# A change to a kernel

A Trainium2 kernel in raw Bass. Each change is traced through the code before it is run; then its result is given, and at the end why.

## The inputs

From the reference program:

~~~python
D_MODEL = 1024
BATCH = 1
SEQ = 512
DEPTH = 1
GRID_W = 64
NA_HEADS = 8
NA_HEAD_DIM = 64
NA_WIDTH = NA_HEADS * NA_HEAD_DIM
NA_WIN_ROWS = 8
NA_WIN_COLS = 16
DIFF_HEADS = 4
DIFF_HEAD_DIM = 64
DIFF_V_DIM = 2 * DIFF_HEAD_DIM
DIFF_QK = DIFF_HEADS * 2 * DIFF_HEAD_DIM
DIFF_WIDTH = DIFF_HEADS * DIFF_V_DIM
MIX_WIDTH = NA_WIDTH + DIFF_WIDTH
IN_WIDTH = 3 * NA_WIDTH + 2 * DIFF_QK + DIFF_WIDTH
IN_SPLITS = (NA_WIDTH, 2 * NA_WIDTH, 3 * NA_WIDTH, 3 * NA_WIDTH + DIFF_QK, 3 * NA_WIDTH + 2 * DIFF_QK)
ATTN_BLOCK = 128
T5_BUCKETS = 32
T5_MAX_DIST = 128
PEER_HEADS = 8
PEER_NKEYS = 128
PEER_N = PEER_NKEYS * PEER_NKEYS
PEER_DKEY = 256
PEER_TOPK = 16
PEER_CHUNK = 128
LN_EPS = 1e-5
DN_ALPHA = (2.0 * DEPTH) ** 0.25
DN_BETA = (8.0 * DEPTH) ** -0.25
NEG_BIG = -1e30
kernel_name = "hybrid_natten_diffattn_peer_encoder"
_drawn_inputs = setup_inputs
def setup_inputs(seed: int = 0) -> dict:
    key = jax.random.key(seed)
    ks = jax.random.split(key, 24)
    nrm = jax.random.normal
    f32 = jnp.float32
    d = D_MODEL
    return {
        "x": nrm(ks[0], (BATCH, SEQ, d), f32),
        "c": nrm(ks[1], (BATCH, d), f32),
        "w_ada": nrm(ks[2], (DEPTH, d, 6 * d), f32) * (0.2 * d ** -0.5),
        "b_ada": nrm(ks[3], (DEPTH, 6 * d), f32) * 0.01,
        "w_in": nrm(ks[4], (DEPTH, d, IN_WIDTH), f32) * d ** -0.5,
        "w_out": nrm(ks[5], (DEPTH, MIX_WIDTH, d), f32) * (MIX_WIDTH ** -0.5 * DN_BETA),
        "na_rpb": nrm(ks[6], (DEPTH, NA_HEADS, 2 * NA_WIN_ROWS - 1, 2 * NA_WIN_COLS - 1), f32) * 0.1,
        "t5_bias": nrm(ks[7], (T5_BUCKETS, DIFF_HEADS), f32) * 0.1,
        "lambda_q1": nrm(ks[8], (DEPTH, DIFF_HEAD_DIM), f32) * 0.1,
        "lambda_k1": nrm(ks[9], (DEPTH, DIFF_HEAD_DIM), f32) * 0.1,
        "lambda_q2": nrm(ks[10], (DEPTH, DIFF_HEAD_DIM), f32) * 0.1,
        "lambda_k2": nrm(ks[11], (DEPTH, DIFF_HEAD_DIM), f32) * 0.1,
        "diff_subln": 1.0 + 0.02 * nrm(ks[12], (DEPTH, DIFF_V_DIM), f32),
        "ln1_g": 1.0 + 0.02 * nrm(ks[13], (DEPTH, d), f32),
        "ln1_b": 0.02 * nrm(ks[14], (DEPTH, d), f32),
        "w_query": nrm(ks[15], (DEPTH, d, PEER_HEADS * PEER_DKEY), f32) * d ** -0.5,
        "sub_keys": nrm(ks[16], (DEPTH, 2, PEER_NKEYS, PEER_DKEY // 2), f32) * (PEER_DKEY // 2) ** -0.5,
        "expert_down": nrm(ks[17], (DEPTH, PEER_N, d), f32) * d ** -0.5,
        "expert_up": nrm(ks[18], (DEPTH, PEER_N, d), f32) * DN_BETA,
        "ln2_g": 1.0 + 0.02 * nrm(ks[19], (DEPTH, d), f32),
        "ln2_b": 0.02 * nrm(ks[20], (DEPTH, d), f32),
    }
def setup_inputs(seed=0):
    import zlib
    import numpy as np
    out = dict(_drawn_inputs(seed))
    spreads = {}
    factors = {'na_rpb': 2.71,
     'lambda_k1': 4.971,
     'lambda_q2': 5.427,
     'diff_subln': 2.797,
     'ln2_g': 2.835,
     'ln2_b': 2.949}
    for name, (base, spread) in spreads.items():
        noise = np.random.default_rng([zlib.crc32(name.encode()), seed]).standard_normal(out[name].shape)
        drawn = base * np.exp(spread * noise) if base else spread * noise
        out[name] = __import__('jax').numpy.asarray(drawn.astype(out[name].dtype))
    for name, factor in factors.items():
        out[name] = (out[name] * factor).astype(out[name].dtype)
    return out
~~~

## The kernel

This version passes the check below. Parts that the changes do not touch are left out, as marked.

~~~python
import math
from contextlib import ExitStack
import numpy as np
import concourse.bass as bass
from concourse import mybir
F32 = mybir.dt.float32
U32 = mybir.dt.uint32
ALU = mybir.AluOpType
ACT = mybir.ActivationFunctionType
AX_X = mybir.AxisListType.X
P = 128
D = 1024
SEQ = 512
TILES = SEQ // P
KB = D // P
HALF = 512
GRID_W = 64
GRID_H = SEQ // GRID_W
NA_HEADS, DH = 8, 64
# ... lines 20 to 23 left out
PEER_HEADS, NKEYS, TOPK = 8, 128, 16
# ... lines 25 to 31 left out
WSLOTS = 5
# ... lines 33 to 36 left out
    STREAM += [("proj", _i), ("ada", ADA_FIRST + _i)]
STREAM += [("ada", i) for i in range(ADA_FIRST + IN_CHUNKS, ADA_CHUNKS)]
CHUNKS = len(STREAM)
ATT = [(t, h) for t in range(TILES) for h in range(NA_HEADS + DIFF_HEADS)]
NA_BIAS_SLOT = [0, 1]
T5_SLOT = 2
# ... lines 43 to 48 stand in the diff
    g = [("na_table", (j,)) for j in range(8)]
    g += [("t5_line", (h, s)) for h in range(DIFF_HEADS) for s in range(2)]
    g += [("keys_t", ())]
    for n, (kind, i) in enumerate(STREAM):
        g += [(kind, (n, i, b)) for b in range(4 if kind == "proj" else 1)]
        if n == ADA_FIRST - 1:
            g += [("h_t", (t, s)) for t in range(TILES) for s in range(2)]
# ... lines 56 to 70 left out
GROUPS = phase_a_groups()
INDEX = {g: i for i, g in enumerate(GROUPS)}
# ... lines 73 to 75 left out
    return on_dve, sum((GROUPS[i][0] in ON_DVE) == on_dve for i in range(g + 1))
LAST_PROJ = INDEX[("proj", (STREAM.index(("proj", IN_CHUNKS - 1)), IN_CHUNKS - 1, 3))]
LAST_ADA = INDEX[("ada", (CHUNKS - 1, ADA_CHUNKS - 1, 0))]
EVAC = [evacuated(g) for g in range(len(GROUPS))]
MAPS_BEFORE = [sum(maps_of(b) for b in range(a)) for a in range(len(ATT) + 1)]
DIFFS_BEFORE = [sum(maps_of(b) == 2 for b in range(a)) for a in range(len(ATT) + 1)]
def build(nc, x, c, w_ada, b_ada, w_in, w_out, na_rpb, t5_bias, lambda_q1, lambda_k1, lambda_q2,
          lambda_k2, diff_subln, ln1_g, ln1_b, w_query, sub_keys, expert_down, expert_up,
          ln2_g, ln2_b, na_place, t5_place, out):
    ctx = ExitStack()
    with ctx:
        def sb(name, shape, dt=F32):
            return ctx.enter_context(nc.sbuf_tensor(name, shape, dt))
# ... lines 89 to 106 stand in the diff
        mixed = region_h[:, :].rearrange("p (t d) -> p t d", t=TILES)
        t5_stage = region_h[:, :].rearrange("p (h j) -> p h j", h=DIFF_HEADS)
        ln2_rows = mods[:, 1:3, :]
        u_cur = mods[:, 0, :]
        qk_t = region_qw[:, 0:16 * HALF].rearrange("p (b s) -> p b s", s=HALF)
        na_stage = region_qw[:, 0:4096]
        t5_place_sb = region_qw[0:T5_BUCKETS, 4096:4096 + D]
        rpb_t = region_qw[0:T5_BUCKETS, 5120:5120 + NA_HEADS * RPB_R]
        t5_lhs = region_qw[0:T5_BUCKETS, 5248:5248 + DIFF_HEADS]
# ... lines 116 to 129 stand in the diff
        x_norm = region_v
        ada_sum = misc[:, 0:1024].rearrange("p (r n) -> p r n", r=2)
        ones = misc[:, 3072:3200]
# ... lines 133 to 139 stand in the diff
        best_v = misc[:, 2368:2384]
        top_if = misc[:, 2560:2592].rearrange("p (a k) -> p a k", a=2)
        best_jf = misc[:, 2592:2624].rearrange("p (a k) -> p a k", a=2)
# ... lines 143 to 159 stand in the diff
        row_sum = small[:, 22:28]
        row_inv = small[:, 28:34]
        mean_var = small[:, 34:36]
        var4 = small[:, 36:40]
        rstd4 = small[:, 40:44]
        neg_half = small[:, 44:48]
        neg_lambda = small[:, 48:49]
# ... lines 167 to 173 stand in the diff
        t5_scr = nc.dram_tensor("t5_scr", [DIFF_HEADS * P * (D + 1)], F32, kind="Internal")
        tables_in = sem("tables_in")
        rpb_in = sem("rpb_in")
        x_in = sem("x_in")
        rows_in = sem("rows_in")
        mods_in = [sem(f"mods_in{i}") for i in range(2)]
        w_in_slot = [sem(f"w_in_slot{i}") for i in range(WSLOTS)]
        pe_group = sem("pe_group")
        act_evac = sem("act_evac")
# ... lines 183 to 190 left out
        ln2_in = sem("ln2_in")
# ... lines 192 to 195 left out
        dve_step = sem("dve_step")
        pool_step = sem("pool_step")
        var_ready = sem("var_ready")
        rstd_ready = sem("rstd_ready")
        h_ready = sem("h_ready")
        exp_done = sem("exp_done")
        diff_done = sem("diff_done")
        mixed_ready = sem("mixed_ready")
        u_ready = sem("u_ready")
# ... lines 205 to 221 stand in the diff
        tile_summed = sem("tile_summed")
        sum_read = sem("sum_read")
        var2_ready = sem("var2_ready")
        sqrt_done = sem("sqrt_done")
        y_ready = sem("y_ready")
        stored = sem("stored")
        y_free = sem("y_free")
        slots_total = TILES * PEER_HEADS * TOPK
        first_attention = INDEX[("scores", (0, 0))]
        block = ctx.enter_context(nc.Block())
        @block.sync
        def _(sp):
# ... lines 234 to 246 left out
            def chunk_used(n):
# ... lines 248 to 250 left out
                else:
                    sp.wait_ge(pe_group, INDEX[("proj", (n, i, 3))] + 1)
            def load_chunk(n):
# ... lines 254 to 257 left out
                sp.dma_start(w_slot[n % WSLOTS], src.rearrange("(k p) n -> p k n", p=P))\
                  .then_inc(w_in_slot[n % WSLOTS], 16)
            for n in range(WSLOTS):
                load_chunk(n)
            sp.wait_ge(pe_group, INDEX[("na_table", (7,))] + 1)
            sp.dma_start(mods[:, :, :], b_ada[0, 2 * D:6 * D].partition_broadcast(P)
                         .rearrange("p (a d) -> p a d", a=4)).then_inc(mods_in[1], 16)
            sp.wait_ge(act_evac, EVAC[INDEX[("na_table", (7,))]][1])
# ... lines 266 to 269 left out
            sp.wait_ge(act_evac, EVAC[INDEX[("t5_line", (DIFF_HEADS - 1, 1))]][1])
# ... lines 271 to 274 left out
            def load_na_bias(t):
                for half in range(2):
                    r = 2 * t + half
                    sp.dma_start(w_flat[NA_BIAS_SLOT[t % 2]][64 * half:64 * half + 64, :].rearrange("p (h s) -> p h s", h=NA_HEADS),
                                 bass.AP(na_scr, (WIN_ROWS - 1 - r) * GRID_W,
                                         [[NA_HEADS * RPB_R * GRID_W, GRID_W], [RPB_R * GRID_W, NA_HEADS],
                                          [1, SEQ]])).then_inc(na_bias_in[t % 2], 16)
# ... lines 282 to 292 left out
            for i, slot in enumerate(OUT_SLOT):
                sp.dma_start(w_slot[slot], w_out[0, :, i * HALF:(i + 1) * HALF]
                             .rearrange("(k p) n -> p k n", p=P)).then_inc(w_in_slot[slot], 16)
            for t in range(2, TILES):
                a = (t - 2) * len(ATT) // TILES + NA_HEADS - 1
                sp.wait_ge(dve_evac, EVAC[INDEX[("scores", (a, 0))]][1])
                load_na_bias(t)
            sp.wait_ge(dve_evac, EVAC[INDEX[("values", (len(ATT) - 1,))]][1])
            for i, v in enumerate((ln1_g, ln1_b)):
                sp.dma_start(ln1_rows[:, i, :], v[0].partition_broadcast(P)).then_inc(ln1_in, 16)
            for i, slot in enumerate(QUERY_SLOT):
                if slot in OUT_SLOT:
                    sp.wait_ge(pe_group, INDEX[("out", (TILES - 1, 1))] + 1)
                sp.dma_start(w_slot[slot], w_query[0, :, i * HALF:(i + 1) * HALF]
                             .rearrange("(k p) n -> p k n", p=P)).then_inc(w_in_slot[slot], 16)
            sp.wait_ge(u_ready, TILES)
            for i, v in enumerate((ln2_g, ln2_b)):
                sp.dma_start(ln2_rows[:, i, :], v[0].partition_broadcast(P)).then_inc(ln2_in, 16)
            sp.sem_inc(y_free, 1)
            with sp.Fori(0, TILES) as t:
                sp.wait_ge(y_ready, t + 1)
                sp.dma_start(out[0, bass.ts(t, P), :], ln_tmp[:, 1, :]).then_inc(stored, 16)
                sp.wait_ge(stored, 16 * t + 16)
                sp.sem_inc(y_free, 1)
            sp.wait_ge(stored, 16 * TILES)
        @block.gpsimd
        def _(pool):
            steps = [0]
            def link(ins):
                steps[0] += 1
                ins.then_inc(pool_step, 1)
                pool.wait_ge(pool_step, steps[0])
            nc.gpsimd.memset(rpb_t, 1.0).then_inc(ones_set, 1)
            link(nc.gpsimd.memset(ident[:, :], 0.0))
            nc.gpsimd.affine_select(out=ident[:, :], in_=ident[:, :], compare_op=ALU.not_equal, fill=1.0,
                                    base=0, pattern=[[-1, P]], channel_multiplier=1).then_inc(consts, 1)
            nc.gpsimd.iota(iota16[:, :], [[1, TOPK]], base=0, channel_multiplier=0,
                           allow_small_or_imprecise_dtypes=True).then_inc(consts, 1)
            link(nc.gpsimd.memset(neg_half, -0.5))
            n = 0
            for width in [1] * TILES + [DIFF_HEADS] * TILES + [1] * (2 * TILES):
                pool.wait_ge(var_ready, n + 1)
                link(nc.gpsimd.tensor_scalar(var4[:, 0:width], var4[:, 0:width], LN_EPS, None, ALU.add))
# ... lines 336 to 365 stand in the diff
                last = None
                for i, (a, b) in enumerate(pairs):
                    last = nc.tensor.matmul(ps, a, b, start=(i == 0), stop=(i == len(pairs) - 1))
                return last
            pe.wait_ge(consts, 2)
            pe.wait_ge(tables_in, 80)
            pe.wait_ge(rpb_in, 16)
            for g, (kind, args) in enumerate(GROUPS):
                ps = bank[g % BANKS]
                if g >= BANKS:
                    on_dve, count = EVAC[g - BANKS]
                    pe.wait_ge(dve_evac if on_dve else act_evac, count)
# ... lines 378 to 398 left out
                elif kind == "proj":
                    n, which, b = args
                    if (which, b) == (0, 0):
                        pe.wait_ge(act_evac, EVAC[INDEX[("h_t", (TILES - 1, 1))]][1])
                    if b == 0:
                        pe.wait_ge(w_in_slot[n % WSLOTS], 16 * (n // WSLOTS + 1))
# ... lines 405 to 409 left out
                elif kind == "scores":
# ... lines 411 to 416 left out
                    if g == first_attention:
                        pe.wait_ge(act_evac, EVAC[LAST_PROJ][1])
# ... lines 419 to 429 left out
                elif kind == "values":
                    a, = args
                    t, h = ATT[a]
                    pe.wait_ge(act_evac, EVAC[INDEX[("probs_t", (a,))]][1])
# ... lines 434 to 441 left out
                elif kind == "out":
                    t, s = args
                    pe.wait_ge(act_evac, EVAC[INDEX[("mix_t", (t, 1))]][1])
# ... lines 445 to 447 left out
                elif kind == "u_t":
                    t, s = args
                    pe.wait_ge(u_ready, t + 1)
# ... lines 451 to 453 left out
                elif kind == "query":
                    t, b = args
                    slot = QUERY_SLOT[b]
                    if b == 0:
                        pe.wait_ge(act_evac, EVAC[INDEX[("u_t", (t, 1))]][1])
                    if t == 0:
                        pe.wait_ge(w_in_slot[slot], 16 * 5)
                    for i in range(4):
                        last = product(ps[:, i * P:(i + 1) * P],
                                       [(w_slot[slot][:, k, i * P:(i + 1) * P], u_t[:, k, :]) for k in range(KB)])
                elif kind == "key_scores":
                    t, b = args
                    pe.wait_ge(act_evac, EVAC[INDEX[("query", (t, b))]][1])
                    for i in range(4):
# ... lines 468 to 474 stand in the diff
                    nc.tensor.matmul(bank[s][:, :], zeros[:, 0:P], zeros, start=True, stop=False)
                with pe.Fori(0, PEER_HEADS // 2) as pair:
                    for k in range(2):
                        for j in range(TOPK):
                            at = (t * (PEER_HEADS // 2) + pair) * 2 * TOPK + k * TOPK + j
                            pe.wait_ge(diag_done, at + 1)
# ... lines 481 to 487 stand in the diff
                    last = nc.tensor.matmul(bank[s][:, :], zeros[:, 0:P], zeros, start=False, stop=True)
                last.then_inc(tile_summed, 1)
        @block.scalar
        def _(act):
            act.wait_ge(tables_in, 80)
            nc.scalar.activation(c_exp, c_col, ACT.Exp, scale=-1.0).then_inc(c_exp_done, 1)
            act.wait_ge(lam_sum, 2)
            nc.scalar.activation(lam, lam, ACT.Exp).then_inc(lam_exp, 1)
            for g, (kind, args) in enumerate(GROUPS):
                ps = bank[g % BANKS]
                if kind == "scores":
                    a, m = args
                    slot = (a % 3) * 2 + m
                    act.wait_ge(max_ready, MAPS_BEFORE[a] + m + 1)
                    nc.scalar.activation(probs[:, a % 3, m, :], probs[:, a % 3, m, :], ACT.Exp,
                                         bias=max_neg[:, slot:slot + 1],
                                         accum_out=row_sum[:, slot:slot + 1]).then_inc(exp_done, 1)
                if kind in ON_DVE:
                    continue
                act.wait_ge(pe_group, g + 1)
                scale = 1.0
# ... lines 509 to 524 left out
                elif kind == "proj":
# ... lines 526 to 530 left out
                    else:
                        dst = qk_t[:, (which // 3) * 8 + (which % 3) * 4 + b, :]
                        if which % 3 == 0:
                            scale = DH ** -0.5
# ... lines 535 to 540 left out
                elif kind == "u_t":
                    t, s = args
                    dst = u_t[:, 4 * s:4 * s + 4, :].rearrange("p k s -> p (k s)")
                elif kind == "query":
                    t, b = args
                    dst = query_t[:, 4 * b:4 * b + 4, :].rearrange("p k s -> p (k s)")
# ... lines 547 to 575 stand in the diff
            steps = [0]
            norms = [0]
            def link(ins):
                steps[0] += 1
                ins.then_inc(dve_step, 1)
                dve.wait_ge(dve_step, steps[0])
            def statistics(src):
                for s in range(2):
                    last = v.bn_stats(stats[:, s, :], src[:, s * HALF:(s + 1) * HALF])
# ... lines 585 to 589 left out
            def normalise(dst, src):
                statistics(src)
                v.tensor_copy(var4[:, 0:1], mean_var[:, 1:2]).then_inc(var_ready, 1)
# ... lines 593 to 596 left out
            v.tensor_copy(t5_rep, t5_lhs.unsqueeze(2).to_broadcast([T5_BUCKETS, DIFF_HEADS, P])).then_inc(c_ready, 2)
# ... lines 598 to 602 left out
            for i in range(2):
                v.tensor_tensor_reduce(out=lam_in[:, 2 * i, :], in0=lam_in[:, 2 * i, :], in1=lam_in[:, 2 * i + 1, :],
                                       scale=1.0, scalar=0.0, op0=ALU.mult, op1=ALU.add,
                                       accum_out=lam[:, i:i + 1]).then_inc(lam_sum, 1)
# ... lines 607 to 612 left out
            for g, (kind, args) in enumerate(GROUPS):
                ps = bank[g % BANKS]
                if kind == "ada":
                    at, n, _ = args
                    dve.wait_ge(w_in_slot[at % WSLOTS], 16 * (at // WSLOTS + 1))
# ... lines 618 to 627 left out
                    dve.wait_ge(pe_group, g + 1)
# ... lines 629 to 634 left out
                    v.scalar_tensor_tensor(out=dst, in0=ps[:, :], scalar=0.0 if part in (0, 3) else 1.0, in1=dst,
                                           op0=ALU.add, op1=ALU.add).then_inc(dve_evac, 1)
                elif kind == "h_t" and args[1] == 0:
# ... lines 638 to 640 left out
                    if t >= 2:
                        dve.wait_ge(pe_group, INDEX[("h_t", (t - 2, 1))] + 1)
                    h = ln_tmp[:, t % 2, :]
                    link(v.tensor_tensor(h, x_norm[:, t, :], mods_a[:, 1, :], ALU.mult))
                    v.tensor_tensor(h, h, mods_a[:, 0, :], ALU.add).then_inc(h_ready, 1)
                elif kind == "scores":
                    a, m = args
                    t, h = ATT[a]
                    slot = (a % 3) * 2 + m
# ... lines 650 to 653 left out
                    if h < NA_HEADS:
                        bias = w_flat[NA_BIAS_SLOT[t % 2]][:, h * SEQ:(h + 1) * SEQ]
                    else:
                        lo = SEQ - P - t * P
                        bias = t5_bias_sb[:, h - NA_HEADS, lo:lo + SEQ]
                    dve.wait_ge(pe_group, g + 1)
                    v.tensor_tensor_reduce(out=probs[:, a % 3, m, :], in0=ps[:, :], in1=bias, scale=1.0,
                                           scalar=-3.0e38, op0=ALU.add, op1=ALU.max,
                                           accum_out=row_max[:, slot:slot + 1]).then_inc(dve_evac, 1)
                    dve.wait_ge(dve_evac, EVAC[g][1])
                    v.tensor_scalar_mul(max_neg[:, slot:slot + 1], row_max[:, slot:slot + 1], -1.0)\
                     .then_inc(max_ready, 1)
                elif kind == "values":
                    a, = args
                    t, h = ATT[a]
                    dve.wait_ge(pe_group, g + 1)
                    if h < NA_HEADS:
                        slot = (a % 3) * 2
                        v.tensor_scalar(mixed[:, t, h * DH:(h + 1) * DH], ps[:, 0:DH], row_inv[:, slot:slot + 1],
                                        None, ALU.mult).then_inc(dve_evac, 1)
# ... lines 674 to 676 left out
                    if h == NA_HEADS + DIFF_HEADS - 1:
                        dve.wait_ge(dve_evac, EVAC[g][1])
# ... lines 679 to 683 left out
                        v.tensor_scalar_mul(var4, var4, 1.0 / P).then_inc(var_ready, 1)
# ... lines 685 to 689 left out
                        v.tensor_tensor(o4, o4, subln[:, :].unsqueeze(1).to_broadcast([P, DIFF_HEADS, P]),
                                        ALU.mult).then_inc(mixed_ready, 1)
                elif kind == "out":
                    t, s = args
                    if (t, s) == (0, 0):
                        dve.wait_ge(dve_evac, EVAC[LAST_ADA][1])
# ... lines 696 to 698 left out
                    dve.wait_ge(pe_group, g + 1)
                    v.tensor_tensor(y, ps[:, :], mods[:, 0, s * HALF:(s + 1) * HALF], ALU.mult).then_inc(dve_evac, 1)
                    dve.wait_ge(dve_evac, EVAC[g][1])
                    link(v.scalar_tensor_tensor(out=y, in0=xs, scalar=ALPHA, in1=y, op0=ALU.mult, op1=ALU.add))
                    if s == 1:
# ... lines 704 to 709 left out
                        v.tensor_tensor(u_sb[:, t, :], tmp, mods[:, 1, :], ALU.add).then_inc(u_ready, 1)
                        dve.wait_ge(u_ready, t + 1)
# ... lines 712 to 715 left out
            local = [0]
            def step(base, ins):
                local[0] += 1
                ins.then_inc(dve_step, 1)
                dve.wait_ge(dve_step, base + local[0])
            def step_alone(base, ins):
                step(base, ins)
                dve.sem_inc(dve_paced, 1)
            def choose_head(base, at):
                local[0] = 0
                step_alone(base, v.tensor_copy(head_scores, key_scores_of(at)))
                for a in range(2):
                    s = head_scores[:, a, :]
                    step_alone(base, v.max(top_v[:, a, 0:8], s))
                    step_alone(base, v.max_index(top_i[:, a, 0:8], top_v[:, a, 0:8], s))
                    step_alone(base, v.match_replace(s, top_v[:, a, 0:8], s, REMOVED))
                    step_alone(base, v.max(top_v[:, a, 8:16], s))
                    step_alone(base, v.max_index(top_i[:, a, 8:16], top_v[:, a, 8:16], s))
                step_alone(base, v.tensor_tensor(cand.rearrange("p (i j) -> p i j", i=TOPK),
                                           top_v[:, 0, :].unsqueeze(2).to_broadcast([P, TOPK, TOPK]),
                                           top_v[:, 1, :].unsqueeze(1).to_broadcast([P, TOPK, TOPK]), ALU.add))
                step_alone(base, v.max(best_v[:, 0:8], cand))
                step_alone(base, v.max_index(best_j[:, 0:8], best_v[:, 0:8], cand))
                step_alone(base, v.match_replace(cand, best_v[:, 0:8], cand, REMOVED))
                step_alone(base, v.max(best_v[:, 8:16], cand))
                step_alone(base, v.max_index(best_j[:, 8:16], best_v[:, 8:16], cand))
                v.tensor_scalar(best_ju[:, 0, :], best_j, 4, None, ALU.logical_shift_right)
                v.tensor_scalar(best_ju[:, 1, :], best_j, 15, None, ALU.bitwise_and)
                step(base, v.tensor_copy(top_if, top_i))
                step(base, v.tensor_copy(best_jf, best_ju))
                step(base, v.tensor_tensor(match.rearrange("p a k e -> p (a k) e"),
                                           best_jf.rearrange("p a k -> p (a k)").unsqueeze(2)
                                           .to_broadcast([P, 2 * TOPK, TOPK]),
                                           iota16[:, :].unsqueeze(1).to_broadcast([P, 2 * TOPK, TOPK]), ALU.is_equal))
                step(base, v.tensor_tensor(match, match, top_if.unsqueeze(2).to_broadcast([P, 2, TOPK, TOPK]), ALU.mult))
                step(base, v.tensor_reduce(found, match, AX_X, ALU.add))
                v.scalar_tensor_tensor(out=expert_idx[:, at * TOPK:(at + 1) * TOPK] if isinstance(at, int)
                                       else expert_idx[:, bass.ds(at * TOPK, TOPK)],
                                       in0=found[:, 0, :], scalar=float(NKEYS), in1=found[:, 1, :],
# ... lines 755 to 817 stand in the diff
                for s in range(2):
                    last = v.tensor_tensor(y[:, s * HALF:(s + 1) * HALF], bank[s][:, :],
                                           mods[:, 3, s * HALF:(s + 1) * HALF], ALU.mult)
                last.then_inc(sum_read, 1)
                dve.wait_ge(sum_read, t + 2)
                step(base, v.scalar_tensor_tensor(out=y, in0=x_sb[:, bass.ds(t, 1), :].rearrange("p a d -> p (a d)"),
                                                  scalar=ALPHA, in1=y, op0=ALU.mult, op1=ALU.add))
                for s in range(2):
                    last = v.bn_stats(stats[:, s, :], y[:, s * HALF:(s + 1) * HALF])
                step(base, last)
                dve.sem_inc(dve_paced, 1)
                v.bn_aggr(mean_var, stats[:, :, :]).then_inc(var2_ready, 1)
                dve.wait_ge(sqrt_done, t + 1)
                step(base, v.reciprocal(rstd4[:, 1:2], rstd4[:, 0:1]))
                step(base, v.tensor_scalar(y, y, mean_var[:, 0:1], rstd4[:, 1:2], ALU.subtract, ALU.mult))
                step(base, v.tensor_tensor(y, y, ln2_rows[:, 0, :], ALU.mult))
# ... lines 834 to 844 stand in the diff
    dve.wait_ge(exp_done, MAPS_BEFORE[a + 1])
    link(v.reciprocal(row_inv[:, lo:lo + n], row_sum[:, lo:lo + n]))
    if n == 2:
        link(v.tensor_tensor(row_inv[:, lo + 1:lo + 2], row_inv[:, lo + 1:lo + 2], neg_lambda, ALU.mult))
        link(v.tensor_scalar(probs[:, a % 3, 1, :], probs[:, a % 3, 1, :], row_inv[:, lo + 1:lo + 2], None, ALU.mult))
        v.scalar_tensor_tensor(out=probs[:, a % 3, 0, :], in0=probs[:, a % 3, 0, :], scalar=row_inv[:, lo:lo + 1],
                               in1=probs[:, a % 3, 1, :], op0=ALU.mult, op1=ALU.add).then_inc(diff_done, 1)
# ... lines 852 to 874 left out
def kernel(**inputs):
# ... lines 876 to 882 left out
    for name, a in given.items():
        arrays[f"in_{name}"] = a
        args.append(nc.dram_tensor(f"in_{name}", a.shape, mybir.dt.from_np(a.dtype), kind="ExternalInput").ap())
    args.append(nc.dram_tensor("out_x", (1, SEQ, D), F32, kind="ExternalOutput").ap())
# ... lines 887 to 889 left out
~~~

## The check

Each version is built for the chip and then run in the instruction-level simulator with its race detector on. The run must end, and the outputs must be finite and agree with the reference within bounds. A version can fail by a data race, a semaphore race, a deadlock, NaN or inf, wrong values, a read of memory that it has not written, or a refusal by the build. The simulator fills memory that was never written with NaN and refuses most reads of bytes that still belong to an earlier tile. The race detector takes semaphore waits and drains, with what follows from them, as order. Queue order serves between TensorE's matmuls and transposes, except in the row-tile case below; on another engine it does not order a compute instruction's write after an earlier compute instruction's read, whatever the distance. It also counts as data races, when nothing orders them, two engines on one PSUM bank and 32-partition quadrant, reads included; two matmuls from different row tiles of one tiling mode into one bank and quadrant; and two Pool instructions in which different Q7 cores both read or both write the same 16 partitions, the cores being counted from each operand's start partition. A wait on an engine's compute instruction covers its earlier compute instructions. Most reads of SBUF or PSUM bytes last written under another tensor's name are refused, padding included.

## Change 1, to the kernel above

~~~diff
--- before.py
+++ after.py
@@ -43,6 +43,8 @@
 OUT_SLOT = [3, 4]
 QUERY_SLOT = [0, 1, 2, 3]
 DOWN_SLOTS, UP_SLOTS = 8, 16
+HEADS = TILES * PEER_HEADS
+LAG = 4
 def maps_of(a):
     return 1 if ATT[a][1] < NA_HEADS else 2
 def phase_a_groups():
@@ -89,18 +91,21 @@
         def sem(name):
             return ctx.enter_context(nc.semaphore(name))
         x_sb = sb("x_sb", [P, TILES, D])
-        big = sb("big", [P, 16 * HALF + (WSLOTS + 1) * KB * HALF])
-        region_qw = big[:, 0:16 * HALF + 4 * KB * HALF]
-        region_h = big[:, 16 * HALF + 4 * KB * HALF:16 * HALF + 5 * KB * HALF]
+        region_q, region_w = 16 * HALF, WSLOTS * KB * HALF
+        big = sb("big", [P, region_q + region_w + 2 * D + KB * SEQ + 4096])
+        at = region_q + region_w
+        key_scores = big[:, at:at + 8192].rearrange("p (h n) -> p h n", h=TILES * PEER_HEADS)
+        ln_tmp = big[:, at:at + 2 * D].rearrange("p (a d) -> p a d", a=2)
+        region_h = big[:, at + 2 * D:at + 2 * D + KB * SEQ]
+        misc = big[:, at + 2 * D + KB * SEQ:at + 2 * D + KB * SEQ + 4096]
+        region_qw = big[:, 0:region_q + region_w]
         region_v = sb("region_v", [P, TILES, D])
         mods = sb("mods", [P, 4, D])
-        misc = sb("misc", [P, 4096])
-        ln_tmp = sb("ln_tmp", [P, 2, D])
         ident = sb("ident", [P, P])
         keys_t = sb("keys_t", [P, 2, NKEYS])
         subln = sb("subln", [P, P])
         expert_idx = sb("expert_idx", [P, TILES * PEER_HEADS * TOPK], U32)
-        gates = sb("gates", [P, TILES * PEER_HEADS * TOPK])
+        weights = sb("weights", [P, TILES * PEER_HEADS * TOPK])
         small = sb("small", [P, 64])
         stats = sb("stats", [P, 2, 6])
         h_t = region_h[:, :].rearrange("p (k s) -> p k s", k=KB)
@@ -116,14 +121,16 @@
         t5_rep = region_qw[0:T5_BUCKETS, 5376:5376 + DIFF_HEADS * P].rearrange("p (h m) -> p h m", m=P)
         keys_nat = region_qw[:, 6144:6144 + 2 * P].rearrange("p (a k) -> p a k", a=2)
         mix_t = region_qw[:, 0:2048].rearrange("p (r k s) -> p r k s", r=2, k=KB)
-        u_t = region_qw[:, 2048:3072].rearrange("p (k s) -> p k s", k=KB)
-        ln1_rows = region_qw[:, 3072:5120].rearrange("p (a d) -> p a d", a=2)
+        u_t = region_qw[:, 4096:5120].rearrange("p (k s) -> p k s", k=KB)
+        ln1_rows = region_qw[:, 2048:4096].rearrange("p (a d) -> p a d", a=2)
         query_t = region_qw[:, 5120:7168].rearrange("p (b s) -> p b s", b=16)
-        w_flat = [big[:, 16 * HALF + (i + i // 4) * KB * HALF:16 * HALF + (i + i // 4 + 1) * KB * HALF]
-                  for i in range(WSLOTS)]
+        w_flat = [big[:, region_q + i * KB * HALF:region_q + (i + 1) * KB * HALF] for i in range(WSLOTS)]
         w_slot = [w.rearrange("p (k n) -> p k n", k=KB) for w in w_flat]
         t5_bias_sb = w_flat[T5_SLOT][:, 0:DIFF_HEADS * T5_SPAN].rearrange("p (h j) -> p h j", h=DIFF_HEADS)
-        rows = region_qw[:, 0:(DOWN_SLOTS + UP_SLOTS) * D].rearrange("p (r d) -> p r d", d=D)
+        downs = [region_qw[:, i * D:(i + 1) * D] for i in range(4)] + [w_flat[4][:, i * D:(i + 1) * D] for i in range(4)]
+        ups = region_qw[:, region_q:region_q + UP_SLOTS * D].rearrange("p (r d) -> p r d", d=D)
+        zeros = region_qw[:, 7168:7168 + HALF]
+        diag = region_qw[:, 7680:8192].rearrange("p (r m) -> p r m", r=4)
         na_place_sb = mods[0:T5_BUCKETS, :, :].rearrange("p t d -> p (t d)")
         v_sb = region_v
         u_sb = region_v
@@ -133,7 +140,6 @@
         mods_a = misc[:, 1024:3072].rearrange("p (a d) -> p a d", a=2)
         probs = misc[:, 0:3072].rearrange("p (r m s) -> p r m s", r=3, m=2)
         probs_t = misc[:, 3072:4096].rearrange("p (r k s) -> p r k s", r=2, k=4)
-        key_scores = big[:, 16 * HALF + 4 * KB * HALF:].rearrange("p (t h n) -> p (t h) n", t=TILES, h=PEER_HEADS)
         head_scores = misc[:, 2048:2304].rearrange("p (a n) -> p a n", a=2)
         top_v = misc[:, 2304:2336].rearrange("p (a k) -> p a k", a=2)
         top_i = misc[:, 2336:2368].bitcast(U32).rearrange("p (a k) -> p a k", a=2)
@@ -143,17 +149,16 @@
         best_ju = misc[:, 2624:2656].bitcast(U32).rearrange("p (a k) -> p a k", a=2)
         found = misc[:, 2656:2688].rearrange("p (a k) -> p a k", a=2)
         best_j = misc[:, 2688:2704].bitcast(U32)
-        gate_exps = misc[:, 2816:2944]
-        gate_arg = misc[:, 3712:3840]
+        gate_exps = misc[:, 2816:2848].rearrange("p (r k) -> p r k", r=2)
+        gate_arg = misc[:, 2848:2880].rearrange("p (r k) -> p r k", r=2)
         cand = misc[:, 2944:3200]
         match = misc[:, 3200:3712].rearrange("p (a k e) -> p a k e", a=2, k=TOPK)
         iota16 = sb("iota16", [P, TOPK])
-        diag = misc[:, 0:4 * P].rearrange("p (r m) -> p r m", r=4)
-        dots = misc[:, 512:544].rearrange("p (r k) -> p r k", r=2)
-        acts = misc[:, 544:576].rearrange("p (r k) -> p r k", r=2)
-        slot_w = misc[:, 576:608].rearrange("p (r k) -> p r k", r=2)
-        cur_idx = sb("cur_idx", [P, 2, TOPK], U32)
-        zeros = misc[:, 640:640 + HALF]
+        dots = misc[:, 3712:3744].rearrange("p (r k) -> p r k", r=2)
+        acts = misc[:, 3744:3776].rearrange("p (r k) -> p r k", r=2)
+        slot_w = misc[:, 3776:3808].rearrange("p (r k) -> p r k", r=2)
+        gate_sum = misc[:, 3808:3810]
+        cur_idx = sb("cur_idx", [P, 4, TOPK], U32)
         c_col = small[:, 0:8]
         c_exp = small[:, 8:16]
         max_neg = small[:, 16:22]
@@ -167,7 +172,6 @@
         lam = small[:, 49:51]
         inv_o = small[:, 51:52]
         row_max = small[:, 52:58]
-        sum8 = sb("sum8", [P, PEER_HEADS])
         lam_in = ln_tmp[:, 0, 0:4 * DH].rearrange("p (a d) -> p a d", a=4)
         bank = [ctx.enter_context(nc.psum_tensor(f"bank{i}", [P, HALF], F32)) for i in range(BANKS)]
         na_scr = nc.dram_tensor("na_scr", [GRID_W * NA_HEADS * RPB_R * GRID_W], F32, kind="Internal")
@@ -205,17 +209,18 @@
         max_ready = sem("max_ready")
         ada_summed = sem("ada_summed")
         idx_ready = sem("idx_ready")
-        best_ready = sem("best_ready")
-        gate_exp = sem("gate_exp")
+        gate_ready = sem("gate_ready")
         pool_paced = sem("pool_paced")
         dve_paced = sem("dve_paced")
-        idx_copied = sem("idx_copied")
+        down_idx_copied = sem("down_idx_copied")
+        up_idx_copied = sem("up_idx_copied")
         down_in = [sem(f"down_in{i}") for i in range(DOWN_SLOTS)]
         up_in = [sem(f"up_in{i}") for i in range(UP_SLOTS)]
         down_free = sem("down_free")
         up_free = sem("up_free")
         act_done = sem("act_done")
         weight_done = sem("weight_done")
+        weight_copied = sem("weight_copied")
         diag_done = sem("diag_done")
         slot_summed = sem("slot_summed")
         zero_set = sem("zero_set")
@@ -336,30 +341,39 @@
                 nc.gpsimd.tensor_tensor(rstd4[:, 0:width], var4[:, 0:width], neg_half[:, 0:width],
                                         ALU.pow).then_inc(rstd_ready, 1)
                 n += 1
-            with pool.Fori(0, TILES * PEER_HEADS // 2) as pair:
-                if True:
-                    for k in range(2):
-                        base = (pair * 2 + k) * TOPK
-                        pool.wait_ge(idx_ready, pair * 2 + k + 1)
-                        nc.gpsimd.tensor_copy(cur_idx[:, k, :], expert_idx[:, bass.ds(base, TOPK)])\
-                          .then_inc(idx_copied, 1)
-                        pool.wait_ge(idx_copied, pair * 2 + k + 1)
-                        for j in range(TOPK):
-                            if j % 4 == 0:
-                                pool.wait_ge(down_free, base + j + 4)
-                                pool.sem_inc(pool_paced, 1)
-                            nc.gpsimd.indirect_dma_start(
-                                rows[:, j % DOWN_SLOTS, :], None, expert_down[0],
-                                bass.IndirectOffsetOnAxis(cur_idx[:, k, j:j + 1], 0))\
-                                .then_inc(down_in[j % DOWN_SLOTS], 16)
-                        for j in range(TOPK):
-                            if j % 4 == 0:
-                                pool.wait_ge(up_free, base + j + 4)
-                                pool.sem_inc(pool_paced, 1)
-                            nc.gpsimd.indirect_dma_start(
-                                rows[:, DOWN_SLOTS + j, :], None, expert_up[0],
-                                bass.IndirectOffsetOnAxis(cur_idx[:, k, j:j + 1], 0))\
-                                .then_inc(up_in[j], 16)
+            def gather_downs(head, k):
+                pool.wait_ge(idx_ready, head + 1)
+                nc.gpsimd.tensor_copy(cur_idx[:, k, :], expert_idx[:, bass.ds(head * TOPK, TOPK)])\
+                  .then_inc(down_idx_copied, 1)
+                pool.wait_ge(down_idx_copied, head + 1)
+                for j in range(TOPK):
+                    if j % 4 == 0:
+                        pool.wait_ge(down_free, head * TOPK + j + 4)
+                        pool.sem_inc(pool_paced, 1)
+                    nc.gpsimd.indirect_dma_start(
+                        downs[j % DOWN_SLOTS], None, expert_down[0],
+                        bass.IndirectOffsetOnAxis(cur_idx[:, k, j:j + 1], 0)).then_inc(down_in[j % DOWN_SLOTS], 16)
+            def gather_ups(head, k):
+                nc.gpsimd.tensor_copy(cur_idx[:, 2 + k, :], expert_idx[:, bass.ds(head * TOPK, TOPK)])\
+                  .then_inc(up_idx_copied, 1)
+                pool.wait_ge(up_idx_copied, head + 1)
+                for j in range(TOPK):
+                    if j % 4 == 0:
+                        pool.wait_ge(up_free, head * TOPK + j + 4)
+                        pool.sem_inc(pool_paced, 1)
+                    nc.gpsimd.indirect_dma_start(
+                        ups[:, j, :], None, expert_up[0],
+                        bass.IndirectOffsetOnAxis(cur_idx[:, 2 + k, j:j + 1], 0)).then_inc(up_in[j], 16)
+            with pool.Fori(0, LAG // 2) as pair:
+                for k in range(2):
+                    gather_downs(pair * 2 + k, k)
+            with pool.Fori(0, (HEADS - LAG) // 2) as pair:
+                for k in range(2):
+                    gather_downs(pair * 2 + k + LAG, k)
+                    gather_ups(pair * 2 + k, k)
+            with pool.Fori((HEADS - LAG) // 2, HEADS // 2) as pair:
+                for k in range(2):
+                    gather_ups(pair * 2 + k, k)
         @block.tensor
         def _(pe):
             def product(ps, pairs):
@@ -468,7 +482,10 @@
                         last = nc.tensor.matmul(ps[:, i * P:(i + 1) * P], query_t[:, 4 * b + i, :],
                                                 keys_t[:, i % 2, :], start=True, stop=True)
                 last.then_inc(pe_group, 1)
+            pe.wait_ge(pe_group, len(GROUPS))
+            pe.sem_inc(up_free, UP_SLOTS)
             pe.wait_ge(zero_set, 1)
+            pe.wait_ge(act_evac, EVAC[-1][1])
             with pe.Fori(0, TILES) as t:
                 pe.wait_ge(sum_read, t + 1)
                 for s in range(2):
@@ -481,7 +498,7 @@
                             pe.wait_ge(up_in[j], ((t * (PEER_HEADS // 2) + pair) * 2 + k + 1) * 16)
                             for s in range(2):
                                 last = nc.tensor.matmul(bank[s][:, :], diag[:, j % 4, :],
-                                                        rows[:, DOWN_SLOTS + j, s * HALF:(s + 1) * HALF],
+                                                        ups[:, j, s * HALF:(s + 1) * HALF],
                                                         start=False, stop=False)
                             last.then_inc(up_free, 1)
                 for s in range(2):
@@ -547,29 +564,46 @@
                 elif kind == "key_scores":
                     t, b = args
                     at = t * PEER_HEADS + 2 * b
+                    if (t, b) == (0, 0):
+                        act.wait_ge(u_ready, TILES)
                     dst = key_scores[:, at:at + 2, :].rearrange("p h n -> p (h n)")
                 nc.scalar.activation(dst, ps if kind in ("keys_t", "na_table", "h_t") else ps[:, :], ACT.Copy, scale=scale).then_inc(act_evac, 1)
-            act.wait_ge(best_ready, 1)
-            nc.scalar.activation(gate_exps, gate_arg, ACT.Exp).then_inc(gate_exp, 1)
-            def retrieve(t, choose_next):
+            def front(head, k):
+                act.wait_ge(gate_ready, head + 1)
+                nc.scalar.activation(gate_exps[:, k, :], gate_arg[:, k, :], ACT.Exp,
+                                     accum_out=gate_sum[:, k:k + 1]).then_inc(act_done, 1)
+                act.wait_ge(down_free, (head + 1) * TOPK + DOWN_SLOTS)
+                nc.scalar.activation(acts[:, k, :], dots[:, k, :], ACT.Gelu).then_inc(act_done, 1)
+            def diagonals(head, k):
+                act.wait_ge(weight_done, head + 1)
+                nc.scalar.activation(slot_w[:, k, :], weights[:, bass.ds(head * TOPK, TOPK)], ACT.Copy)\
+                  .then_inc(weight_copied, 1)
+                act.wait_ge(weight_copied, head + 1)
+                for j in range(TOPK):
+                    act.wait_ge(up_free, head * TOPK + j + UP_SLOTS - 4 + 1)
+                    nc.scalar.activation(diag[:, j % 4, :], ident[:, :], ACT.Copy,
+                                         scale=slot_w[:, k, j:j + 1]).then_inc(diag_done, 1)
+            def finish_tile(t):
+                act.wait_ge(var2_ready, t + 1)
+                nc.scalar.activation(rstd4[:, 0:1], mean_var[:, 1:2], ACT.Sqrt, bias=var4[:, 0:1]).then_inc(sqrt_done, 1)
+            with act.Fori(0, LAG // 2) as pair:
+                for k in range(2):
+                    front(pair * 2 + k, k)
+            with act.Fori(0, TILES - 1) as t:
                 with act.Fori(0, PEER_HEADS // 2) as pair:
                     for k in range(2):
-                        head = (t * (PEER_HEADS // 2) + pair) * 2 + k
-                        act.wait_ge(down_free, (head + 1) * TOPK + DOWN_SLOTS)
-                        nc.scalar.activation(acts[:, k, :], dots[:, k, :], ACT.Gelu).then_inc(act_done, 1)
-                        act.wait_ge(weight_done, head + 1)
-                        for j in range(TOPK):
-                            act.wait_ge(up_free, head * TOPK + j + UP_SLOTS - 4 + 1)
-                            nc.scalar.activation(diag[:, j % 4, :], ident[:, :], ACT.Copy,
-                                                 scale=slot_w[:, k, j:j + 1]).then_inc(diag_done, 1)
-                if choose_next:
-                    act.wait_ge(best_ready, t + 2)
-                    nc.scalar.activation(gate_exps, gate_arg, ACT.Exp).then_inc(gate_exp, 1)
-                act.wait_ge(var2_ready, t + 1)
-                nc.scalar.activation(rstd4[:, 0:1], mean_var[:, 1:2], ACT.Sqrt, bias=var4[:, 0:1]).then_inc(sqrt_done, 1)
-            with act.Fori(0, TILES - 1) as t:
-                retrieve(t, True)
-            retrieve(TILES - 1, False)
+                        head = t * PEER_HEADS + pair * 2 + k
+                        front(head + LAG, k)
+                        diagonals(head, k)
+                finish_tile(t)
+            with act.Fori((HEADS - PEER_HEADS) // 2, (HEADS - LAG) // 2) as pair:
+                for k in range(2):
+                    front(pair * 2 + k + LAG, k)
+                    diagonals(pair * 2 + k, k)
+            with act.Fori((HEADS - LAG) // 2, HEADS // 2) as pair:
+                for k in range(2):
+                    diagonals(pair * 2 + k, k)
+            finish_tile(TILES - 1)
         @block.vector
         def _(dve):
             v = nc.vector
@@ -755,63 +789,48 @@
                                        op0=ALU.mult, op1=ALU.add).then_inc(idx_ready, 1)
             def key_scores_of(at):
                 return key_scores[:, bass.ds(at, 1), :].rearrange("p h (a n) -> p (h a) n", a=2)
-            def gate_argument(head, base):
-                step(base, v.tensor_tensor(gate_arg[:, bass.ds(head * TOPK, TOPK)], best_v,
-                                           best_v[:, 0:1].to_broadcast([P, TOPK]), ALU.subtract))
+            def choose(head, k, base):
+                choose_head(base, head)
+                step(base, v.tensor_tensor(gate_arg[:, k, :], best_v, best_v[:, 0:1].to_broadcast([P, TOPK]),
+                                           ALU.subtract))
+                dve.sem_inc(gate_ready, 1)
                 assert local[0] == CHOOSE_STEPS
-            def finish_gates(t, base, local_base):
-                local[0] = local_base
-                e = gate_exps.rearrange("p (h k) -> p h k", h=PEER_HEADS)
-                dve.wait_ge(gate_exp, t + 1)
-                step(base, v.tensor_reduce(sum8[:, :], e, AX_X, ALU.add))
-                step(base, v.reciprocal(sum8[:, :], sum8[:, :]))
-                step(base, v.tensor_tensor(gates[:, bass.ds(t * PEER_HEADS * TOPK, PEER_HEADS * TOPK)]
-                                           .rearrange("p (h k) -> p h k", h=PEER_HEADS), e,
-                                           sum8[:, :].unsqueeze(2).to_broadcast([P, PEER_HEADS, TOPK]), ALU.mult))
+            def dots_and_weights(pair, tile, base, choose_last=True):
+                u_row = u_sb[:, tile, :] if isinstance(tile, int) else \
+                    u_sb[:, bass.ds(tile, 1), :].rearrange("p a d -> p (a d)")
+                v.tensor_copy(u_cur, u_row).then_inc(dve_step, 1)
+                dve.wait_ge(dve_step, base + 1)
+                dve.sem_inc(dve_paced, 1)
+                base = base + 1
+                for k in range(2):
+                    head = pair * 2 + k
+                    for j in range(TOPK):
+                        slot = j % DOWN_SLOTS
+                        dve.wait_ge(down_in[slot], (head * 2 + j // DOWN_SLOTS + 1) * 16)
+                        v.tensor_tensor_reduce(out=downs[slot], in0=downs[slot], in1=u_cur, scale=1.0,
+                                               scalar=0.0, op0=ALU.mult, op1=ALU.add,
+                                               accum_out=dots[:, k, j:j + 1]).then_inc(down_free, 1)
+                    if k == 0 or choose_last:
+                        choose(head + 1, 1 - k, base)
+                        base = base + CHOOSE_STEPS
+                    dve.wait_ge(act_done, (head + 1) * 2)
+                    local[0] = 0
+                    step(base, v.reciprocal(gate_sum[:, k:k + 1], gate_sum[:, k:k + 1]))
+                    base = base + 1
+                    v.scalar_tensor_tensor(out=weights[:, head * TOPK:(head + 1) * TOPK] if isinstance(head, int)
+                                           else weights[:, bass.ds(head * TOPK, TOPK)], in0=gate_exps[:, k, :],
+                                           scalar=gate_sum[:, k:k + 1], in1=acts[:, k, :],
+                                           op0=ALU.mult, op1=ALU.mult).then_inc(weight_done, 1)
             dve.wait_ge(consts, 2)
-            dve.wait_ge(act_evac, EVAC[INDEX[("key_scores", (0, 3))]][1])
-            first = steps[0]
-            with dve.Fori(0, PEER_HEADS) as h:
-                choose_head(first + h * CHOOSE_STEPS, h)
-                gate_argument(h, first + h * CHOOSE_STEPS)
-            first += PEER_HEADS * CHOOSE_STEPS
-            dve.sem_inc(best_ready, 1)
-            finish_gates(0, first, 0)
-            first += GATE_STEPS
+            dve.wait_ge(act_evac, EVAC[INDEX[("key_scores", (0, 0))]][1])
             v.memset(zeros, 0.0).then_inc(zero_set, 1)
             v.memset(var4[:, 0:1], LN_EPS)
-            dve.wait_ge(ln2_in, 32)
-            dve.wait_ge(act_evac, EVAC[-1][1])
             dve.sem_inc(sum_read, 1)
             dve.sem_inc(down_free, DOWN_SLOTS)
-            dve.sem_inc(up_free, UP_SLOTS)
-            def retrieve(t, choose_next):
-                start = first + t * TILE_STEPS
-                v.tensor_copy(u_cur, u_sb[:, bass.ds(t, 1), :].rearrange("p a d -> p (a d)")).then_inc(dve_step, 1)
-                dve.wait_ge(dve_step, start + 1)
-                dve.sem_inc(dve_paced, 1)
-                with dve.Fori(0, PEER_HEADS // 2) as pair:
-                    for k in range(2):
-                        head = (t * (PEER_HEADS // 2) + pair) * 2 + k
-                        for j in range(TOPK):
-                            slot = j % DOWN_SLOTS
-                            dve.wait_ge(down_in[slot], (head * 2 + j // DOWN_SLOTS + 1) * 16)
-                            v.tensor_tensor_reduce(out=rows[:, slot, :], in0=rows[:, slot, :], in1=u_cur, scale=1.0,
-                                                   scalar=0.0, op0=ALU.mult, op1=ALU.add,
-                                                   accum_out=dots[:, k, j:j + 1]).then_inc(down_free, 1)
-                        dve.wait_ge(act_done, head + 1)
-                        v.tensor_tensor(slot_w[:, k, :], acts[:, k, :], gates[:, bass.ds(head * TOPK, TOPK)],
-                                        ALU.mult).then_inc(weight_done, 1)
-                        if choose_next:
-                            base = start + 1 + (pair * 2 + k) * CHOOSE_STEPS
-                            choose_head(base, head + PEER_HEADS)
-                            gate_argument(pair * 2 + k, base)
-                base = start + 1
-                if choose_next:
-                    base = base + PEER_HEADS * CHOOSE_STEPS
-                    dve.sem_inc(best_ready, 1)
-                    finish_gates(t + 1, base, 0)
-                    base = base + GATE_STEPS
+            first = steps[0]
+            choose(0, 0, first)
+            dve.wait_ge(act_evac, EVAC[INDEX[("key_scores", (TILES - 1, 3))]][1])
+            def finish_tile(t, base):
                 local[0] = 0
                 y = ln_tmp[:, 0, :]
                 dve.wait_ge(tile_summed, t + 1)
@@ -834,11 +853,29 @@
                 assert local[0] == NORM_STEPS
                 dve.wait_ge(y_free, t + 1)
                 v.tensor_tensor(ln_tmp[:, 1, :], y, ln2_rows[:, 1, :], ALU.add).then_inc(y_ready, 1)
+            first += CHOOSE_STEPS
+            with dve.Fori(0, LAG // 2) as pair:
+                dots_and_weights(pair, 0, first + pair * PAIR_STEPS)
+            first += LAG // 2 * PAIR_STEPS
+            dve.wait_ge(ln2_in, 32)
+            pairs = PEER_HEADS // 2
             with dve.Fori(0, TILES - 1) as t:
-                retrieve(t, True)
-            retrieve(TILES - 1, False)
-CHOOSE_STEPS, GATE_STEPS, NORM_STEPS = 23, 3, 5
-TILE_STEPS = 1 + PEER_HEADS * CHOOSE_STEPS + GATE_STEPS + NORM_STEPS
+                base = first + t * TILE_STEPS
+                with dve.Fori(0, (PEER_HEADS - LAG) // 2) as pair:
+                    dots_and_weights(t * pairs + pair + LAG // 2, t, base + pair * PAIR_STEPS)
+                base = base + (PEER_HEADS - LAG) // 2 * PAIR_STEPS
+                with dve.Fori(0, LAG // 2) as pair:
+                    dots_and_weights((t + 1) * pairs + pair, t + 1, base + pair * PAIR_STEPS)
+                finish_tile(t, base + LAG // 2 * PAIR_STEPS)
+            first += (TILES - 1) * TILE_STEPS
+            with dve.Fori(0, (PEER_HEADS - LAG) // 2 - 1) as pair:
+                dots_and_weights(pair + (TILES - 1) * pairs + LAG // 2, TILES - 1, first + pair * PAIR_STEPS)
+            first += ((PEER_HEADS - LAG) // 2 - 1) * PAIR_STEPS
+            dots_and_weights(HEADS // 2 - 1, TILES - 1, first, choose_last=False)
+            finish_tile(TILES - 1, first + PAIR_STEPS - CHOOSE_STEPS)
+CHOOSE_STEPS, NORM_STEPS = 23, 5
+PAIR_STEPS = 1 + 2 * (CHOOSE_STEPS + 1)
+TILE_STEPS = PEER_HEADS // 2 * PAIR_STEPS + NORM_STEPS
 def finish_maps(v, dve, link, a, row_inv, row_sum, exp_done, neg_lambda, probs, diff_done):
     lo = (a % 3) * 2
     n = maps_of(a)
~~~

### Trace

1. The hunks in order.
 - Constants HEADS=32, LAG=4.
 - One tensor `big` now holds w_flat[4] before the tail, plus ln_tmp, region_h and misc. `gates` becomes `weights`.
 - u_t, ln1_rows, w_flat, downs, ups, zeros, diag move inside region_qw.
 - key_scores moves onto ln_tmp, region_h and misc[0:2048].
 - gate_exps, gate_arg, dots, acts, slot_w, gate_sum are re-cut in misc. cur_idx gets 4 rows, sum8 goes.
 - Semaphores gate_ready, down_idx_copied, up_idx_copied, weight_copied arrive; best_ready, gate_exp, idx_copied go.
 - Pool: separate down and up gathers, ups 4 heads late. PE: up_free start and an act_evac wait. ACT: `front`, `diagonals`, `finish_tile`. DVE: `dots_and_weights`, new step constants.

2. Layout in floats. region_q=8192, region_w=5*8*512=20480, at=28672. ln_tmp is 28672:30720, region_h 30720:34816, misc 34816:38912. key_scores is 28672:36864, so it ends at misc 2048, where head_scores starts. The small misc views run 2816:2848, 2848:2880, cand 2944:3200, match 3200:3712, then 3712 to 3810; no two overlap. In region_qw: ln1_rows 2048:4096, u_t 4096:5120, query_t 5120:7168, zeros 7168:7680, diag 7680:8192. downs 0-3 take 0:4096 and downs 4-7 w_flat[4]; ups take w_flat[0..3].

3. Space. `big` was 32768 and, with misc and ln_tmp, 38912; it is 38912 now. x_sb, region_v, mods add 12288; ident, keys_t, subln 512; expert_idx and weights 1024; small 64, stats 12, iota16 16, cur_idx 64. The printed sum is 52892 floats, 211568 bytes, against about 208 KiB, which the Trainium skill's SBUF page gives as usable. Net growth is 128-32=96 bytes. It fits.

4. Does ACT overwrite live bytes with key_scores? `if (t, b) == (0, 0): act.wait_ge(u_ready, TILES)`. The fourth u_ready is the last DVE instruction that reads the ln_tmp scratch. Mixed has been read by then, as out(3) follows mix_t(3), and probs earlier still.
 Could the wait deadlock? The group order is left out, but query(0,3) needs slot 3, whose load waits for `INDEX[("out", (TILES - 1, 1))] + 1`; in PE order all out groups must precede that query. DVE then reaches u_ready=4 with nothing needed from key_scores. Closed.

5. Early reuse of downs. DVE gives 8 to down_free after `EVAC[INDEX[("key_scores", (0, 0))]][1]`. That follows u_ready=4, hence mix_t, ln1_rows and slot 4's last out read are finished. PE may still read u_t and query_t, which lie outside downs and zeros. var4's memset also follows the last normalisation. ups wait for `pe.sem_inc(up_free, UP_SLOTS)`, after `pe.wait_ge(pe_group, len(GROUPS))`: all query weight reads are complete.
 PE's zero matmuls on banks 0 and 1 now follow zero_set and the last act_evac. Key scores are the last groups on ACT, so no old reader of a bank remains.

6. Pool slots. For down item n the wait is n+4: head 0 asks 4, 8, 12, 16, and 12 means items 0-3 consumed after the initial 8. For ups n+4 after 16 means items through n-13 consumed, exactly the four being replaced. In the middle, head 10 at j=0 asks 164 of both.
 cur_idx[k] is rewritten two heads on. The intervening head h+1 at j=12 asks down_free 16(h+1)+16, which means 16(h+1)+8 items used, so all of head h landed. For ups it means 16(h+1) used, also all of head h. down_in and up_in each have one transfer outstanding, because reissue follows the consumer's wait.
 Loops: downs 0-3; then downs 4-31 with ups 0-27; then ups 28-31.

7. DVE trips. choose(0); pairs 0,1 (heads 0-3); for t=0: pairs 2,3 on u tile 0, pairs 4,5 on tile 1; t=2: pairs 10,11 then 12,13; then pair 14; then literal pair 15. Each head h chooses h+1; head 31 chooses none. So 0..31 are each chosen once.
 Step counts: choose is 1+10+1+5+5+1=23; a pair is 1+2*24=49; the last is 26=49-23. TILE_STEPS is 4*49+5, and finish_tile has five steps. All waits agree.
 The u_cur rewrite follows the reciprocal's step wait, which covers the earlier dot reads.

8. Is the two-deep gate ring safe? choose(h+1) writes gate_arg[1-k] after DVE waited `act_done` 2h for head h-1, which covers both ACT reads. ACT's Exp for head h waits gate_ready h+1, signalled after choose(h)'s final step wait, which covers the weights instruction of head h-2. That protects gate_exps, gate_sum and acts. dots[k] is rewritten by head h+2 after act_done 2(h+1). Gelu's wait 16(h+1)+8 is exact. The accum_out overwrite matches row_sum's reuse in attention, where three slots recur with no clear printed.

9. Could ACT overwrite slot_w[k] while its own earlier scale reads are open? The queue alone does not order that. diagonals(h+1) at j=15 waits up_free 16(h+1)+28, so 16(h+1)+12 items are used by PE; PE waited diag_done for each, so all head-h diagonal activations are complete. The new copy's reader waits weight_copied. diag[j%4] waits n+13, meaning item n-4 is consumed. At n=0 it is 13, met by the initial 16, after all old reads of those bytes.

10. Cycle test. DVE at head h waits front(h), behind diagonals(h-5) on ACT, which needs ups(h-5), behind downs(h-1) on Pool, already consumed by DVE. At a tile end, finish_tile(0) needs diagonals(7), behind front(11); DVE has done heads 0-11 and ups(7) follows downs(11). Pool may stall in downs(12), later than ups(7). PE's tile 1 waits sum_read 2, given by DVE's finish_tile(0); ACT's diagonals(8) come after its finish_tile(0). At the end, fronts reach 31 with diagonals 24-27, then 28-31, then finish_tile(3). No cycle.

11. ln_tmp aliases heads 0-7 of key_scores; finish_tile(0) writes it after choose(12), with all 32 heads evacuated by the (3,3) wait. Sync's store is guarded by y_ready and y_free. ln2_rows (mods 1:3) is disjoint from u_cur, and ln2_in is awaited before the first finish_tile.

12. Weighing: no step found a fault. Riskiest is key_scores over ln_tmp, region_h and probs, closed by `act.wait_ge(u_ready, TILES)`; next the slot_w rewrite, closed by the up_free wait. What remains is the left-out group order, constrained by the query load's wait. The forecast is a pass.

Verdict before the run: it passes the check (chance of passing: 83 in 100).

### Result

The version passed the check.

## Why change 1 passed

A near version failed with a data race:

~~~text
RaceCondition: Single-core race (core 0)
WRITE(cur_idx) without proper synchronization with prior op READ(cur_idx) that updates up_in0 to 448, but this WRITE only waited on up_in0 >= 432.
Prior Instruction I-414 :  PL DMACopy out=[dt.float32@big_set+8192:[[38912, 128], [1, 1024]]] in=[dt.float32@in_expert_up_set:[[1024, 16384], [1, 1024]], dt.uint32@cur_idx_set+16:[[32, 128], [1, 1]], R[Pool_last_index_412]] queue=qPoolDynamic mode=Copy oob_is_err=True cce_op=AluOpType.bypass single_packet=False ant_dge_precooked=False  update:S[up_in0]+=16
[cut]
~~~

From that version to this one (the hunks that bear on the fault; one other is left out):

~~~diff
--- before.py
+++ after.py
@@ -159,5 +159,5 @@
         slot_w = misc[:, 3776:3808].rearrange("p (r k) -> p r k", r=2)
         gate_sum = misc[:, 3808:3810]
-        cur_idx = sb("cur_idx", [P, 2, TOPK], U32)
+        cur_idx = sb("cur_idx", [P, 4, TOPK], U32)
         c_col = small[:, 0:8]
         c_exp = small[:, 8:16]
@@ -342,7 +342,7 @@
                                         ALU.pow).then_inc(rstd_ready, 1)
                 n += 1
-            def gather_downs(head):
+            def gather_downs(head, k):
                 pool.wait_ge(idx_ready, head + 1)
-                nc.gpsimd.tensor_copy(cur_idx[:, 0, :], expert_idx[:, bass.ds(head * TOPK, TOPK)])\
+                nc.gpsimd.tensor_copy(cur_idx[:, k, :], expert_idx[:, bass.ds(head * TOPK, TOPK)])\
                   .then_inc(down_idx_copied, 1)
                 pool.wait_ge(down_idx_copied, head + 1)
@@ -353,7 +353,7 @@
                     nc.gpsimd.indirect_dma_start(
                         downs[j % DOWN_SLOTS], None, expert_down[0],
-                        bass.IndirectOffsetOnAxis(cur_idx[:, 0, j:j + 1], 0)).then_inc(down_in[j % DOWN_SLOTS], 16)
-            def gather_ups(head):
-                nc.gpsimd.tensor_copy(cur_idx[:, 1, :], expert_idx[:, bass.ds(head * TOPK, TOPK)])\
+                        bass.IndirectOffsetOnAxis(cur_idx[:, k, j:j + 1], 0)).then_inc(down_in[j % DOWN_SLOTS], 16)
+            def gather_ups(head, k):
+                nc.gpsimd.tensor_copy(cur_idx[:, 2 + k, :], expert_idx[:, bass.ds(head * TOPK, TOPK)])\
                   .then_inc(up_idx_copied, 1)
                 pool.wait_ge(up_idx_copied, head + 1)
~~~

The place that broke in the near version was the Pool engine's index buffer. Each `indirect_dma_start` reads `cur_idx` asynchronously, so the next `tensor_copy` into those bytes needs a wait that covers the earlier gathers. The message supplies this rule, and the Trainium skill's DMA page says a completion semaphore is the ordering available.

The near version kept one up row, `cur_idx[:, 1, :]` (`cur_idx_set+16`). Head 27's first gather takes `up_in0` to 28*16 = 448. Its last wait, at j=12, is `up_free` 27*16+16 = 448; less the initial 16, that shows 432 items used, so heads 0 to 26, hence `up_in0 >= 432`. Only `gather_ups` writes that row, and head 28's own j=12 wait would have shown 448, so the write is head 28's copy. The loops of the near version are not printed.

Now `cur_idx[:, 2 + k, :]` is rewritten two heads later. By then head h+1's j=12 wait, `pool.wait_ge(up_free, head * TOPK + j + 4)`, has required 16(h+1)+16, so PE has used all 16(h+1) items of heads 0 to h. PE used each only after `pe.wait_ge(up_in[j], ...)`, so every gather of head h has landed. For head 29's copy over head 27, the wait at head 28 proves 448 items.

On a chip. No chip run of this version is shown, and a pass in the simulator leaves that open.

The trace in hindsight. The forecast was right. Step 6 decided the near version's point: "cur_idx[k] is rewritten two heads on", with head h+1 at j=12 proving 16(h+1) up items used, so all of head h had landed. Recounted, its down figure 16(h+1)+8 also holds, as do 211568 bytes, the 23 and 49 step counts and the 16(h+1)+28 wait.

Step 4 rested partly on the left-out group order, and step 8 leaned on `row_sum`'s reuse with no clear printed. For the simulator, the pass settles both, and the cycle test of step 10. The last step ranked `key_scores` and `slot_w` as riskiest, not `cur_idx`, which step 6 had already closed.

To carry over. When a gather reads its offsets from an SBUF row, check that the copy refilling that row comes after a wait covering every earlier gather from it. With a slot-free semaphore, subtract the initial credit and see whether the last wait reaches that head or only the one before.
